# A change to a kernel

A Trainium2 kernel in raw Bass. Each change is traced through the code before it is run; then its result is given, and at the end why.

## The inputs

From the reference program:

~~~python
D_MODEL = 1024
BATCH = 1
SEQ = 1024
DEPTH = 2
DEC_BATCH = 8
DEC_SEQ = 8
PAST_LEN = 8192
PAGE_SIZE = 128
N_EVEN = (DEPTH + 1) // 2
N_ODD = DEPTH // 2
RET_HEADS = 4
RET_DK = D_MODEL // 16
RET_DV = D_MODEL // 8
RET_KEY = RET_HEADS * RET_DK
RET_VALUE = RET_HEADS * RET_DV
RET_CHUNK = 128
ROPE_BASE = 10000.0
LRU_WIDTH = D_MODEL // 2
LRU_BLOCKS = 8
LRU_BLOCK = LRU_WIDTH // LRU_BLOCKS
CONV_W = 4
LRU_C = 8.0
GLA_HEADS = 4
GLA_KEY = D_MODEL // 2
GLA_VALUE = D_MODEL
GLA_DK = GLA_KEY // GLA_HEADS
GLA_DV = GLA_VALUE // GLA_HEADS
GLA_RANK = 16
GLA_TAU = 16.0
GLA_CHUNK = 64
D_FF = 4 * D_MODEL
EPS = 1e-6
EVEN_IN = 2 * RET_KEY + 2 * RET_VALUE + 2 * LRU_WIDTH
EVEN_SPLITS = (RET_KEY, 2 * RET_KEY, 2 * RET_KEY + RET_VALUE, 2 * RET_KEY + 2 * RET_VALUE,
               2 * RET_KEY + 2 * RET_VALUE + LRU_WIDTH)
EVEN_MIX = RET_VALUE + LRU_WIDTH
ODD_IN = 2 * GLA_KEY + 2 * GLA_VALUE + GLA_RANK
kernel_name = 'hybrid_retention_rglru_gla_decode_step'
~~~

The reference program's inputs, by name, type and shape:

~~~text
x_prompt: float32 [1, 1024, 1024]
x_sample: float32 [8, 8, 1024]
state_ret: float32 [1, 8, 4, 64, 128]
state_lru: float32 [1, 8, 512]
state_conv: float32 [1, 8, 3, 512]
state_gla: float32 [1, 8, 4, 128, 256]
norm_mix: float32 [2, 1024]
norm_mlp: float32 [2, 1024]
norm_final: float32 [1024]
w_in_even: float32 [1, 1024, 2560]
w_out_even: float32 [1, 1024, 1024]
conv_w: float32 [1, 4, 512]
conv_b: float32 [1, 512]
lru_w_a: float32 [1, 8, 64, 64]
lru_b_a: float32 [1, 512]
lru_w_i: float32 [1, 8, 64, 64]
lru_b_i: float32 [1, 512]
lru_lambda: float32 [1, 512]
w_in_odd: float32 [1, 1024, 3088]
gla_w_gate2: float32 [1, 16, 512]
gla_b_gate: float32 [1, 512]
gla_norm: float32 [1, 256]
w_out_odd: float32 [1, 1024, 1024]
w_up: float32 [2, 1024, 4096]
w_down: float32 [2, 4096, 1024]
~~~

## The kernel

This version passes the check below. Parts that the changes do not touch are left out, as marked.

~~~python
from contextlib import ExitStack
import numpy as np
import concourse.bass as bass
from concourse import mybir
ALU = mybir.AluOpType
ACT = mybir.ActivationFunctionType
AX = mybir.AxisListType
F32 = mybir.dt.float32
F32R = mybir.dt.float32r
U32 = mybir.dt.uint32
P = 128
D = 1024
KT = D // P
SEQ = 1024
NS, LS = 8, 8
TS = NS * LS
T = SEQ + TS
# ... lines 18 to 21 left out
CHUNKS = [(c * CH, CH) for c in range(SEQ // CH)] + [(SEQ, TS)]
LAST = len(CHUNKS) - 1
RH, RDK, RDV = 4, 64, 128
HALF = RDK // 2
GH, GDK, GDV = 4, 128, 256
# ... lines 27 to 69 left out
G_OH = G_MASKS + TS + SLEVELS * TS // 2
G_RS = G_OH + NS
N_CSG = G_RS + TS
N_CST = max(N_CSA, N_CSG)
EORDER = [0, 1, 2, 3, 4, 5, LAST, 6, 7]
NORM_BANK = (3, 4, 5, 7)
def even_schedule():
    s = [("G", 0), ("G", 1)]
    between = {(2, 0): [("CONV", 0)], (3, 0): [("CONV", 1)], (3, 2): [("GATE", 0)], (4, 0): [("CONV", 2)],
# ... lines 79 to 81 left out
    for u in range(2, 16):
        for g in range(3):
            s += [("S", u, g)] + between.get((u, g), [])
    halves = [("S", 16 + i // 6, i // 2 % 3, i % 2) for i in range(24)]
    take = lambda n: [halves.pop(0) for _ in range(n)]
    s.append(("RA", EORDER[0]))
    for k, c in enumerate(EORDER):
        if k + 1 < len(EORDER):
            s.append(("RA", EORDER[k + 1]))
        if k < 6:
            s += take(1) + [("RB", c)] + take(1)
            if k == 3:
                s += [("RNM", 0, h) for h in range(RH)]
            s += take(2)
            if k == 2:
                s.append(("RN1", 0))
# ... lines 98 to 101 left out
        elif c == LAST:
# ... lines 103 to 105 left out
        else:
            s.append(("RB", c))
            s += [("RX", 2, 1), ("RX", 3, 1), ("RL", 0), ("RL", 1)] if k == 7 else [("RN1", 2), ("RL", 2), ("RL", 3)]
    s += [("RES",)] + [("RNM", 2, h) for h in range(RH)] + [("RT",)]
    return s
def odd_units():
    units = [("low",)] + [("q", 0), ("k", 0), ("v", 0, 0), ("v", 0, 1)]
    for h in range(1, GH):
        units += [("q", h), ("k", h)] + ([("r", h - 2)] if h > 1 else []) + [("v", h, 0), ("v", h, 1)]
    return units + [("r", t) for t in range(GH - 2, 2 * GH)]
UNITS = odd_units()
UNIT_AT = {u: n for n, u in enumerate(UNITS)}
# ... lines 118 to 123 stand in the diff
        own = groups(*[("r", t) for t in range(GH - 2, 2 * GH)])
        counts = [2, 2, 2, 2, 2, 2, 3, 1, 2]
# ... lines 126 to 132 stand in the diff
    if e >= 3 * GH:
        return [], []
    x = lambda *vs: [i for v in vs for i in (("X", e, v), ("XE", e, v))]
    q = lambda *vs: [("Q", e, v) for v in vs]
    if turn == 0:
        return x(6, 5), x(4)
    if turn == 1:
        return [("KD", e), ("DE", e)] + x(3, 2) + q(6), [("P", e)] + q(5)
    return x(1) + [("XE", e, 0)] + q(4, 3), q(2, 1, 0)
def odd_schedule():
    S = lambda unit: [("S", UNIT_AT[unit], g) for g in range(3)]
    low, q0, k0, v0, v1 = (S(u) for u in UNITS[:5])
    s = low + q0[:1] + [("GL",)] + q0[1:] + k0[:1] + [("L", 0, 0), ("L", 0, 1)] + k0[1:2] + [("SPA", 0, 0, 1), ("L", 0, 2)]
# ... lines 146 to 153 stand in the diff
            k = 9 * h + p
            e = 3 * h + p // 3
            turn = (p + 1) % 3
            prep = prepare(e + 2 if turn == 0 else e + 1, turn)
            last = k == len(PLACES) - 1
            half = [("S", u, g, part) for u, g in fill[p] for part in range(2)]
# ... lines 160 to 169 stand in the diff
                if lines is not None:
                    s.append(("L", h + 1, lines))
                if k + 1 == len(PLACES) - 1:
                    s += [("MIX", 0), ("MIX", 1)]
            if soft is not None:
                s.append(("SPD", h + 1, soft, soft + 1))
                if h == 0 and soft < 2:
                    s.append(("SPA", 1, soft + 1, soft + 2))
            norm = p % 3 == 0 and e > 0
# ... lines 179 to 190 stand in the diff
                elif not norm or len(half) > 1:
# ... lines 192 to 203 stand in the diff
            if p % 3 == 2 and not last:
                s.append(("GN1", h, p // 3))
            if lines is not None:
                s.append(("SPA", h + 1, lines, lines + 1))
    s += [("GNM", GH - 1, 2), ("MIX", 5), ("GN2", GH - 1, 2), ("GMIX",), ("MIX", 6), ("MIX", 7)]
    return s
def build(nc, xT, ws, prm_in, csa, csg, cs_in, wla, wli, wg2_in, st_ret, st_lru, st_conv, st_gla,
          yT, retp_o, rets_o, lru_o, conv_o, glap_o, glas_o, x_spill):
    ctx = ExitStack()
    with ctx:
# ... lines 214 to 222 left out
        GA = freed("GA", [P, 16, T])
        RA1 = sb("RA1", [P, 2, 8, T], F32R)
        EB = freed("EB", [P, 16, T])
# ... lines 226 to 236 left out
        ONES = sb("ONES", [P, P])
# ... lines 238 to 241 left out
        OD = sb("OD", [P, N_SMALL])
# ... lines 243 to 245 left out
        KM = [w.rearrange("p (b d) -> p b d", b=2) for w in (EV[0:TS, 2648:3160], EV[0:TS, 768:1280])]
        SM = EV[:, 1024:1368]
        MIXED = [4, 5, 6, 7, 0, 1, 2, 3]
        PS = ctx.enter_context(nc.psum_tensor("PS", [P, 8, 512], F32))
# ... lines 250 to 259 left out
        gemm_done, psum_free = sem("gemm_done"), sem("psum_free")
# ... lines 261 to 285 left out
        gl_high, gl_ready, x0_ready, gn_sum = sem("gl_high"), sem("gl_ready"), sem("x0_ready"), sem("gn_sum")
# ... lines 287 to 289 left out
        gkv_turned, gkv_copied, gsc_done, gsc_masked = sem("gkv_turned"), sem("gkv_copied"), sem("gsc_done"), sem("gsc_masked")
        gu_done, gs_updated, go_done, go_copied = sem("gu_done"), sem("gs_updated"), sem("go_done"), sem("go_copied")
        gn_sq, gn_ms, gn_log, gn_rs, gn_done = sem("gn_sq"), sem("gn_ms"), sem("gn_log"), sem("gn_rs"), sem("gn_done")
# ... lines 293 to 319 left out
        gKM = GA[0:TS, 6, 0:NS * GDK].rearrange("p (b d) -> p b d", b=NS)
        gscr = GA[:, 7:16, :].rearrange("p a t -> p (a t)")
        at = [0]
        def take(n):
            at[0] += n
            return gscr[:, at[0] - n:at[0]]
        gLV = [take(LEVELS * 384).rearrange("p (l n) -> p l n", l=LEVELS) for _ in range(2)]
        gSB = take(NS * GDV).rearrange("p (b d) -> p b d", b=NS)
        gKD = [take(384) for _ in range(2)]
# ... lines 329 to 332 left out
        rounded = RA1[:, :, :, :].rearrange("p a t n -> p (a t n)")[0:96, 7 * T + at[0]:]
        GLH, WGH = rounded[:, 0:T], rounded[:, T:T + GH * GDK]
        WG2 = OD[0:96, 0:512]
        gKVT = [OD[:, 1024:1408], OD[:, 1408:1792]]
        gSQ = OD[:, 1792:2560]
        gSC = [MK[:, 0:CH], MK[:, CH:2 * CH]]
        gSCS = MK[:, 2 * CH:2 * CH + TS]
# ... lines 340 to 362 left out
        def state(c, i=0, j=0):
            return {6: 14, 7: 15, LAST: 6 + 2 * i + j}.get(c, c)
        def states_before(item):
            return sum(i[0] == "RCU" or (i[0] == "RB" and i[1] < LAST) for i in even[:even.index(item)])
        def place(h, c):
            return PLACES.index((h, c))
# ... lines 369 to 372 left out
        def softened(e):
            h, g = divmod(e, 3)
            return next(nth(*i) for i in odd if i[0] == "SPD" and i[1] == h and i[2] <= g < i[3])
        def update(h, c, pair=0):
            return (2 * PAIRS + 4) * h + {6: 10, 7: 11, LAST: 6 + pair}.get(c, c)
        def updates_before(item):
            k = sum(i[0] == "B" for i in odd[:odd.index(item)])
            return update(*PLACES[k - 1], pair=PAIRS - 1) + 1
        N_AHEAD = sum(i[0] == "L" for i in odd[:odd.index(("B", 0, 0))])
# ... lines 382 to 391 left out
        def _(sp):
# ... lines 393 to 401 left out
            for w, src in enumerate((wla, wli)):
                for half in range(2):
                    sp.dma_start(LW[64 * half:64 * (half + 1), w, :, 64 * half:64 * (half + 1)],
                                 src[half]).then_inc(lw_loaded, 16)
# ... lines 406 to 418 left out
            sp.wait_ge(gp_stored, 16 * GH)
            sp.wait_ge(gsb_stored, 16 * GH)
        @block.gpsimd
        def _(pool):
            def parts(n, half, slot, first):
                pool.wait_ge(w_loaded[slot], 16 * half + 16)
                if not first:
                    pool.wait_ge(gemm_done, 6 * n - 6)
                nc.gpsimd.tensor_tensor(WH[:, slot, :], WR[:, slot, :], ZERO[:, 0:1].to_broadcast([P, 1024]),
                                        ALU.add).then_inc(w_high, 1)
# ... lines 429 to 440 left out
            for j in range(4):
                n = N_STEPS - 4 + j
                pool.wait_ge(w_loaded[n % 2], 16 * (n // 2) + 16)
                nc.gpsimd.tensor_tensor(RB[:, 0, j, 0:1024], WR[:, n % 2, :], ZERO[:, 0:1].to_broadcast([P, 1024]),
                                        ALU.add).then_inc(w_high, 1)
# ... lines 446 to 449 left out
        def _(pe):
            def mm(out, lhsT, rhs, start, stop):
                return nc.tensor.matmul(out, lhsT, rhs, start=start, stop=stop, skip_group_check=True)
# ... lines 453 to 473 left out
            def first_step(n, src, f, norm=None, after_two=False, order=range(KT), between=None):
                slot = n % 2
                pe.wait_ge(w_split, n + 1)
                for at, k in enumerate(order):
                    if at == 2 and between is not None:
                        between()
                    pe.wait_ge(h_low, 8 * f + at + 1)
                    for g, (s, size) in enumerate(GROUPS):
                        if at == 0 and n:
                            pe.wait_ge(psum_free, bank_free(n, g, 0, False, after_two))
                        out = PS[:, g, 0:size]
                        wh, wl = WH[:, slot, k * P:(k + 1) * P], WL[:, slot, k * P:(k + 1) * P]
                        hi, lo = src[:, 0, k, s:s + size], src[:, 1, k, s:s + size]
                        mm(out, wh, hi, at == 0, False)
                        mm(out, wh, lo, False, False)
                        last = mm(out, wl, hi, False, at == KT - 1)
                        if at == KT - 1:
                            last.then_inc(gemm_done, 2)
                if norm is not None:
                    rms(norm)
# ... lines 494 to 505 left out
            def mlp(n0, layer, parts_of, norm):
                def one(kind, c, j, n, slot, alow, after_two, parts_of=None, norm=None):
# ... lines 508 to 515 left out
                    for o in range(2):
                        for g in range(3):
                            group(n, slot, g, RA1, [4 * (c % 2) + k for k in range(FCH)], 4 * o,
                                  o=o, two=True, after_two=after_two or j > 0, signal=1)
                for m, (kind, c, j) in enumerate(MLP_HEAD):
                    one(kind, c, j, n0 + m, (n0 + m) % 2, 0, False, parts_of if m == 0 else None,
                        norm if m < 2 else None)
# ... lines 523 to 529 left out
            def last_down(n0):
                pe.wait_ge(a_low, 96 + 96)
                for g, (s, size) in enumerate(GROUPS):
                    for m in range(KT):
# ... lines 534 to 541 left out
                        for k in range(FCH):
                            at = (4 * (m % 2) + k) * P
                            wh, wl = RB[:, 0, m // 2, at:at + P], RB[:, 1, m // 2, at:at + P]
                            hi, lo = RA1[:, 0, 4 + k, s:s + size], RA1[:, 1, 4 + k, s:s + size]
                            mm(out, wh, hi, k == 0, False)
                            mm(out, wh, lo, False, False)
                            last = mm(out, wl, hi, False, k == FCH - 1)
# ... lines 549 to 552 left out
            def last_rms(g):
# ... lines 554 to 557 left out
                nc.tensor.matmul(PS[:, 7, 0:size], ONES[:, :], RS[:, s:s + size],
                                 start=True, stop=True).then_inc(ms_done, 1)
            def head_sum(item):
# ... lines 561 to 569 left out
                nc.tensor.matmul(PS[:, NORM_BANK[h], 0:size], ONES[:, :], NB[:, h, 0:size],
                                 start=True, stop=True).then_inc(rn_ms, 1)
            ident = CST[:, A_ID:A_ID + P]
            for item in even:
                kind = item[0]
                if kind in "GS":
                    u = item[1]
                    if u == 0:
                        first_step(0, RA0, 0)
                    else:
                        if len(item) == 4:
                            half = range(KT // 2 * item[3], KT // 2 * (item[3] + 1))
                            group(u, u % 2, item[2], RA0, half, half[0], part=item[3])
                            continue
# ... lines 584 to 603 left out
                elif kind == "RA":
# ... lines 605 to 625 left out
                    for j in range(2):
                        out = PS[0:n, 5, 2 * n * j:2 * n * (j + 1)].rearrange("p (h t) -> p h t", h=2)
                        last = mm(out, KN[:, j, s:s + n], X[:, 2 * j:2 * j + 2, s:s + n], j == 0, j == 1)
                    last.then_inc(sc_done, 1)
                elif kind == "RB":
# ... lines 631 to 638 left out
                    if 0 < c < LAST:
                        pe.wait_ge(s_updated, state(c))
                        for j in range(2):
                            out = PS[:, 6, 256 * j:256 * (j + 1)].rearrange("p (h t) -> p h t", h=2)
                            mm(out, SR[:, j, :], X[:, 2 * j:2 * j + 2, s:s + n], j == 0, False)
                    for h in range(RH):
                        last = mm(PS[:, 6, n * h:n * (h + 1)], kv[0:n, 256 + 128 * h:256 + 128 * (h + 1)],
                                  SC[k % 2][0:n, n * h:n * (h + 1)], c in (0, LAST) and h == 0, c < LAST and h == RH - 1)
                    if c == LAST:
                        continue
# ... lines 649 to 651 left out
                    for j in range(2):
                        last = mm(PS[:, 7, 256 * j:256 * (j + 1)], kv[:, 128 * j:128 * (j + 1)],
                                  kv[:, 256 + 256 * j:256 + 256 * (j + 1)], j == 0, j == 1)
                    last.then_inc(u_done, 1)
                elif kind == "RCO":
# ... lines 657 to 659 left out
                    by_head = PS[:, 6, 0:RH * TS].rearrange("p (h t) -> p h t", h=RH)
                    for b in (2 * i, 2 * i + 1):
                        for j in range(2):
                            last = mm(by_head[:, 2 * j:2 * j + 2, LS * b:LS * (b + 1)], RST[j][:, b, :],
                                      X[:, 2 * j:2 * j + 2, SEQ + LS * b:SEQ + LS * (b + 1)], False, b == NS - 1 and j == 1)
                    if i == PAIRS - 1:
                        last.then_inc(o_done, 1)
                elif kind == "RCU":
                    i, j = item[1:]
                    kv = KVT[EORDER.index(LAST) % 2]
                    pe.wait_ge(km_built, i + 1)
                    pe.wait_ge(s_updated, state(LAST, i, j))
                    if (i, j) == (0, 0):
                        pe.wait_ge(rn_log, before("RNM", item))
                    for b in range(2):
                        last = mm(PS[:, 7, 256 * b:256 * (b + 1)], KM[i % 2][:, b, 128 * j:128 * (j + 1)],
                                  kv[0:TS, 256 + 256 * j:256 + 256 * (j + 1)], b == 0, b == 1)
# ... lines 677 to 682 left out
            for m in range(N_OUT):
                n = B_EVEN_OUT + m
                if m == 0:
                    first_step(n, RA1, 1, order=MIXED, between=last_sums)
                else:
                    step(n, n % 2, RA1)
# ... lines 689 to 705 left out
            for item in odd:
                kind = item[0]
                if kind == "S":
                    u, g = item[1:3]
                    n = B_ODD_IN + u
                    if len(item) == 4:
                        half = range(KT // 2 * item[3], KT // 2 * (item[3] + 1))
                        group(n, n % 2, g, RB, half, half[0], part=item[3])
# ... lines 714 to 717 left out
                    elif g == 0:
                        first_step(n, RB, 3, 2, after_two=True)
                elif kind == "L":
# ... lines 721 to 728 left out
                    else:
                        pe.wait_ge(gs_updated, updates_before(item))
                        pe.wait_ge(gn_log, ahead("GNM", *item))
                    nc.tensor.matmul(PS[:, lg_bank(i), 0:size], WGH[:, GDK * h:GDK * (h + 1)], GLH[:, s:s + size],
                                     start=True, stop=True).then_inc(lg_done, 1)
                elif kind == "A":
                    h, c = item[1:]
                    k = place(h, c)
                    s, n = CHUNKS[c]
                    g = c // 3
                    e = 3 * h + g
                    loc = s - GROUPS[g][0]
                    pe.wait_ge(qk_ready, nth("P", e))
                    pe.wait_ge(psum_free, made(("v", h, 1), g))
# ... lines 743 to 748 stand in the diff
                    last.then_inc(gkv_turned, 1)
                    if k:
                        pe.wait_ge(gsc_masked, k)
                    flat = PS[:, 3:5, :].rearrange("p a b -> p (a b)")
                    nc.tensor.matmul(flat[0:n, 0:n], gK(h)[:, s:s + n], gQ(h)[:, s:s + n], start=True, stop=True)
                    score(h, c, range(SPLIT, LEVELS) if c < LAST else ())
                elif kind == "A2":
                    h, c = item[1:]
                    score(h, c, range(SPLIT) if c < LAST else range(SLEVELS)).then_inc(gsc_done, 1)
                elif kind == "B":
                    h, c = item[1:]
                    k = place(h, c)
# ... lines 761 to 763 left out
                    kvt = gKVT[k % 2]
                    pe.wait_ge(gkv_copied, k + 1)
# ... lines 766 to 768 left out
                    if c == LAST:
                        for v in range(2):
                            mm(PS[:, 6, 128 * v:128 * v + TS], kvt[0:TS, 128 * (v + 1):128 * (v + 2)], gSCS[0:TS, :],
                               v == 0, False)
                        continue
                    u = update(h, c)
                    if u:
                        pe.wait_ge(gs_updated, u)
                    if c:
                        for v in range(2):
                            mm(PS[:, 6, 128 * v:128 * (v + 1)], gST[:, 128 * v:128 * (v + 1)], gQD[e % 2][:, loc:loc + n],
                               v == 0, False)
                    for v in range(2):
                        last = mm(PS[:, 6, 128 * v:128 * (v + 1)], kvt[:, 128 * (v + 1):128 * (v + 2)], gSC[k % 2],
                                  c == 0 and v == 0, v == 1)
                    last.then_inc(go_done, 1)
                    if ahead("GNM", *item):
                        pe.wait_ge(gn_log, ahead("GNM", *item))
                    if ahead("L", *item):
                        pe.wait_ge(lg_read, ahead("L", *item))
                    mm(PS[:, 7, 0:256], kvt[:, 0:128], kvt[:, 128:384], True, True).then_inc(gu_done, 1)
                elif kind == "CO":
# ... lines 791 to 794 left out
                    for b in (2 * i, 2 * i + 1):
                        loc = SEQ - GROUPS[2][0] + LS * b
                        for v in range(2):
                            last = mm(PS[:, 6, 128 * v + LS * b:128 * v + LS * (b + 1)],
                                      gSB[:, b, 128 * v:128 * (v + 1)], gQD[e % 2][:, loc:loc + LS],
                                      False, v == 1 and b == NS - 1)
                    if i == PAIRS - 1:
                        last.then_inc(go_done, 1)
                elif kind == "CU":
                    h, i = item[1:]
                    kvt = gKVT[place(h, LAST) % 2]
# ... lines 806 to 825 stand in the diff
            last_down(B_MLP1)
        @block.scalar
        def _(act):
            count = [0]
            def link(ins):
                count[0] += 1
                ins.then_inc(act_step, 1)
                act.wait_ge(act_step, count[0])
            A = nc.scalar.activation
            def high(f, k, dst, gain):
# ... lines 836 to 849 left out
            def outputs(n0, f, gain, norm):
                for k in range(KT):
                    act.wait_ge(psum_free, 6 * (n0 + k + 1))
                    high(f, k, RB, gain)
                    square(norm, k, SQT)
                rstd(norm)
            def mlp(n0, layer, f, gain, norm):
                def one(n, v, tile):
                    for g, (s, size) in enumerate(GROUPS):
# ... lines 859 to 861 left out
                        A(RA1[:, 0, tile, s:s + size], TR[:, grp(g)], ACT.Copy).then_inc(a_high, 1)
# ... lines 863 to 874 left out
                for k in range(KT):
# ... lines 876 to 879 left out
                    square(norm, k, SQT)
                rstd(norm)
# ... lines 882 to 925 left out
            for item in even:
# ... lines 927 to 971 left out
                elif kind == "RA":
# ... lines 973 to 977 left out
                    if k > 1:
                        then = EORDER[k - 2]
                        act.wait_ge(o_done, k - 1)
                        act.wait_ge(u_done, state(then, PAIRS - 1, 1) + 1)
# ... lines 982 to 985 left out
                elif (kind == "RB" and item[1] < LAST) or item == ("RCO", PAIRS - 1):
                    c = item[1] if kind == "RB" else LAST
# ... lines 988 to 1013 left out
                elif kind == "RH":
                    if item[1] == 4:
                        act.wait_ge(gemm_done, 6 * B_EVEN_OUT)
                    high(1, item[1], RA1, None)
                elif kind == "RL":
                    h = item[1]
                    act.wait_ge(gated, RH + h + 1)
                    A(RA1[:, 0, h, 0:768], X[:, h, 0:768], ACT.Copy).then_inc(early_high, 1)
                elif kind == "RES":
# ... lines 1023 to 1025 left out
                    act.wait_ge(s_updated, 2 * PAIRS + 8)
                    act.dma_start(retp_o, SR[:, :, :].rearrange("p a d -> p (a d)")).then_inc(stored, 16)
                elif kind == "RT":
# ... lines 1029 to 1031 left out
                    for h in range(RH):
                        act.wait_ge(mix_done, h + 1)
                        A(RA1[:, 0, h, 768:T], X[:, h, 768:T], ACT.Copy).then_inc(h_high, 1)
# ... lines 1035 to 1044 left out
            for item in odd:
# ... lines 1046 to 1051 left out
                elif kind == "SPA":
                    h, g0, g1 = item[1:]
                    cols = slice(GROUPS[g0][0], GROUPS[g1 - 1][0] + GROUPS[g1 - 1][1])
                    act.wait_ge(lg_read, nth("L", h, g1 - 1))
# ... lines 1056 to 1090 left out
                elif kind == "A":
# ... lines 1092 to 1095 left out
                    if k > 1:
                        then = PLACES[k - 2]
                        act.wait_ge(go_done, k - 1)
                        act.wait_ge(gu_done, update(*then, pair=PAIRS - 1) + 1)
                    A(gKVT[k % 2][0:n, :], PS[0:n, 5, 0:384], ACT.Copy).then_inc(gkv_copied, 1)
# ... lines 1101 to 1104 left out
                    if c == 1 and h:
                        act.wait_ge(gs_updated, update(h - 1, 7) + 1)
                        act.dma_start(glap_o[h - 1], gST).then_inc(gp_stored, 16)
                elif (kind == "B" and item[2] < LAST) or (kind == "CO" and item[2] == PAIRS - 1):
# ... lines 1109 to 1115 left out
                    if c == 6:
                        act.wait_ge(gs_updated, update(h, LAST, PAIRS - 1) + 1)
                        act.dma_start(glas_o[h], gSB).then_inc(gsb_stored, 16)
                elif kind == "GN1":
# ... lines 1120 to 1124 left out
                    A(gSQ.rearrange("p (v t) -> p v t", v=2)[:, :, 0:size], X[:, 2 * h:2 * h + 2, s:s + size],
                      ACT.Square).then_inc(gn_sq, 1)
                elif kind == "GNM":
                    h, g = item[1:]
                    size = GROUPS[g][1]
                    act.wait_ge(gn_ms, 3 * h + g + 1)
                    A(gSQ[:, 0:size], PS[:, 7, 0:size], ACT.Ln, bias=EPST[:, 0:1], scale=1.0 / GDV).then_inc(gn_log, 1)
                    act.wait_ge(gn_log, 3 * h + g + 1)
                    A(gSQ[:, 0:size], gSQ[:, 0:size], ACT.Exp, scale=-0.5).then_inc(gn_rs, 1)
# ... lines 1134 to 1139 left out
                elif kind == "MIX":
                    k = item[1]
                    if k == 0:
                        act.wait_ge(gsc_done, len(PLACES))
                        act.wait_ge(gkv_turned, len(PLACES))
                        act.wait_ge(gu_done, update(GH - 1, LAST, PAIRS - 1) + 1)
                        act.wait_ge(gmix_done, 18)
                    if k == 6:
                        act.wait_ge(gs_updated, update(GH - 1, 7) + 1)
                        act.dma_start(glap_o[GH - 1], gST).then_inc(gp_stored, 16)
# ... lines 1150 to 1159 left out
        def _(dve):
# ... lines 1161 to 1178 left out
            def add_square(r, k, SQ):
# ... lines 1180 to 1184 left out
                V.tensor_tensor(RS[:, :], RS[:, :], SQ, ALU.add).then_inc(square_used, 1)
            def project(n, g, dst, norm):
                s, size = GROUPS[g]
                dve.wait_ge(rs_ready, 3 * norm + g + 1)
                dve.wait_ge(gemm_done, 6 * n + 2 * (g + 1))
                V.tensor_tensor(dst, PS[:, bank(n, g), 0:size], RS[:, s:s + size], ALU.mult).then_inc(psum_free, 2)
            def outputs(n0, turn, f, gain, norm, at):
                for m in range(N_OUT):
                    dve.wait_ge(xr_loaded[m], 16 * (turn + 1))
                    for g, (s, size) in enumerate(GROUPS):
                        dve.wait_ge(gemm_done, 6 * (n0 + m) + 2 * (g + 1))
                        V.tensor_tensor(X[:, m, s:s + size], PS[:, g, 0:size], EB[:, at(m), s:s + size],
                                        ALU.add).then_inc(psum_free, 2)
# ... lines 1198 to 1202 left out
            def mlp(n0, layer, f, gain, norm):
                def up(n, v, tile, first):
                    for g, (s, size) in enumerate(GROUPS):
                        if first:
                            dve.wait_ge(rs_ready, 3 * (norm - 1) + g + 1)
# ... lines 1208 to 1212 left out
                    for g, (s, size) in enumerate(GROUPS):
                        dve.wait_ge(a_high, v + g + 1)
                        V.tensor_tensor(RA1[:, 1, tile, s:s + size], TR[:, grp(g)],
                                        RA1[:, 0, tile, s:s + size].bitcast(F32), ALU.subtract).then_inc(a_low, 1)
                def down(n, j, last=False):
                    for o in range(2):
                        for g, (s, size) in enumerate(GROUPS):
# ... lines 1220 to 1222 left out
                            V.tensor_tensor(x, PS[:, g, 0:size], x, ALU.add).then_inc(psum_free, 1)
# ... lines 1224 to 1247 left out
            def last_add(g, m):
# ... lines 1249 to 1252 left out
                V.tensor_tensor(RS[:, grp(g)], RS[:, grp(g)], TR[:, 384 * (m % 2):384 * (m % 2) + size],
                                ALU.add).then_inc(square_used, 1)
# ... lines 1255 to 1258 left out
            def last_down(n0):
                for g, (s, size) in enumerate(GROUPS):
                    for m in range(KT):
# ... lines 1262 to 1265 left out
                        V.tensor_tensor(X[:, m, grp(g)], PS[:, q % 7, 0:size], X[:, m, grp(g)],
                                        ALU.add).then_inc(psum_free, 1)
# ... lines 1268 to 1276 left out
            V.memset(ONES[:, :], 1.0).then_inc(consts_set, 1)
            V.memset(EPST[:, 0:1], EPS).then_inc(consts_set, 1)
            V.memset(EPST[:, 1:2], 1.0).then_inc(consts_set, 1)
            def first_add(k):
# ... lines 1281 to 1283 left out
                V.tensor_tensor(RS[:, :], RS[:, :], EB[:, 8 + k, :], ALU.add).then_inc(square_used, 1)
# ... lines 1285 to 1334 left out
            for item in even:
# ... lines 1336 to 1371 left out
                elif kind == "L1":
# ... lines 1373 to 1377 left out
                    V.scalar_tensor_tensor(X[:, f, :], EB[:, 12 + f, :], 1.0, X[:, f, :], ALU.add, ALU.mult).then_inc(l1_dve, 1)
# ... lines 1379 to 1394 left out
                elif kind == "ROPE":
                    w = item[1]
                    first, second = EB[:, 2 * w, :], EB[:, 2 * w + 1, :]
# ... lines 1398 to 1423 left out
                elif kind == "RA":
                    c = item[1]
                    mask_scores(c)
                    if c == LAST:
# ... lines 1428 to 1431 left out
                elif kind == "RB" and item[1] < LAST:
                    u = state(item[1])
                    dve.wait_ge(u_done, u + 1)
                    for h in range(RH):
                        rows, j = slice(64 * (h % 2), 64 * (h % 2 + 1)), h // 2
                        at = 256 * j + 128 * (h % 2)
                        last = V.scalar_tensor_tensor(SR[rows, j, :], SR[rows, j, :], CST[rows, A_GC + j:A_GC + j + 1],
                                                      PS[rows, 7, at:at + 128], ALU.mult, ALU.add)
# ... lines 1440 to 1444 left out
                elif kind == "RCU":
                    i, j = item[1:]
                    u = state(LAST, i, j)
                    dve.wait_ge(u_done, u + 1)
                    for half in range(2):
                        rows = slice(64 * half, 64 * (half + 1))
                        pair = PS[rows, 7, :].rearrange("p (b n) -> p b n", b=2)[:, :, 128 * half:128 * (half + 1)]
                        last = V.scalar_tensor_tensor(RST[j][rows, 2 * i:2 * i + 2, :], RST[j][rows, 2 * i:2 * i + 2, :],
                                                      CST[rows, A_GC + 2 + j:A_GC + 3 + j], pair, ALU.mult, ALU.add)
                        if half == 0:
# ... lines 1455 to 1457 left out
                    if j == 1 and i + 2 < PAIRS:
# ... lines 1459 to 1472 left out
                elif kind == "RH":
                    low(1, item[1], RA1, None, MIXED.index(item[1]))
# ... lines 1475 to 1496 left out
            for item in odd:
                kind = item[0]
                if kind == "S" and item[3:] != (0,):
                    u, g = item[1:3]
                    n = B_ODD_IN + u
                    if UNITS[u][0] == "r":
# ... lines 1503 to 1508 left out
                        if j in RING:
                            waiting.append(j)
# ... lines 1511 to 1522 left out
                elif kind == "L":
# ... lines 1524 to 1528 left out
                    V.tensor_scalar(gSP(h)[:, s:s + size], PS[:, lg_bank(i), 0:size], prm(C_BG + h), -1.0, ALU.add,
                                    ALU.mult).then_inc(lg_read, 1)
                elif kind == "SPD":
                    h, g0, g1 = item[1:]
                    cols = slice(GROUPS[g0][0], GROUPS[g1 - 1][0] + GROUPS[g1 - 1][1])
                    dve.wait_ge(lg_soft, nth("SPA", *item[1:]))
                    link(V.scalar_tensor_tensor(gSP(h)[:, cols], gSP(h)[:, cols], 0.0, gB(h)[:, cols], ALU.max, ALU.add))
                    for c in range(3 * g0, 3 * g1):
                        s, n = CHUNKS[c]
                        keep = ONES[:, 0:n] if c < LAST else CST[:, G_RS:G_RS + TS]
                        if c == LAST:
                            dve.wait_ge(csg_loaded, 16)
                        last = V.tensor_tensor_scan(gB(h)[:, s:s + n], keep, gSP(h)[:, s:s + n], 0.0, ALU.mult, ALU.add)
# ... lines 1542 to 1546 left out
                elif kind == "KD":
                    e = item[1]
                    h, g = divmod(e, 3)
# ... lines 1550 to 1563 left out
                elif kind == "X":
                    e, v = item[1:]
                    h, g = divmod(e, 3)
# ... lines 1567 to 1574 left out
                elif kind == "P":
                    e = item[1]
                    h, g = divmod(e, 3)
# ... lines 1578 to 1587 left out
                elif kind == "Q":
                    e, v = item[1:]
                    h, g = divmod(e, 3)
# ... lines 1591 to 1604 left out
                elif kind == "A2":
                    h, c = item[1:]
                    k = place(h, c)
                    n = CHUNKS[c][1]
                    levels, col = (LEVELS, G_MASK) if c < LAST else (SLEVELS, G_MASKS)
# ... lines 1610 to 1614 left out
                    scores = gSCS[0:n, :] if c == LAST else gSC[k % 2]
# ... lines 1616 to 1629 left out
                    if c == LAST:
                        kvt = gKVT[k % 2]
                        dve.wait_ge(gkv_copied, k + 1)
                        V.tensor_tensor(gKM, kvt[0:TS, 0:GDK].unsqueeze(1).to_broadcast([TS, NS, GDK]),
                                        CST[0:TS, G_OH:G_OH + NS].unsqueeze(2).to_broadcast([TS, NS, GDK]),
                                        ALU.mult).then_inc(gkm_built, 1)
                elif kind == "B" and item[2] < LAST:
                    h, c = item[1:]
                    u = update(h, c)
                    dve.wait_ge(gu_done, u + 1)
                    if c == 0:
                        if h:
                            dve.wait_ge(gp_stored, 16 * h)
                        V.tensor_copy(gST, PS[:, 7, 0:256]).then_inc(gs_updated, 1)
                    else:
                        dve.wait_ge(gs_updated, u)
                        V.scalar_tensor_tensor(gST, gST, GDEC[:, c:c + 1], PS[:, 7, 0:256],
                                               ALU.mult, ALU.add).then_inc(gs_updated, 1)
                elif kind == "CU":
                    h, i = item[1:]
                    dve.wait_ge(gu_done, update(h, LAST, i) + 1)
# ... lines 1651 to 1663 stand in the diff
                elif kind == "GN2":
                    h, g = item[1:]
                    dve.wait_ge(gn_rs, 3 * h + g + 1)
                    for v in range(2):
                        x = X[:, 2 * h + v, grp(g)]
                        last = V.scalar_tensor_tensor(x, x, prm(C_GN + v), gSQ[:, 0:GROUPS[g][1]], ALU.mult, ALU.mult)
                        if v == 0:
                            step(last)
                    settle()
                    last.then_inc(gn_done, 1)
                    dve.wait_ge(gn_done, 3 * h + g + 1)
                elif kind == "MIX":
                    k = item[1]
                    if k == 3:
                        dve.wait_ge(gsb_stored, 16 * GH)
                    if k == 6:
                        dve.wait_ge(go_done, len(PLACES))
                        dve.wait_ge(gp_stored, 16 * GH)
                    low(4, k, RA1, None)
# ... lines 1683 to 1691 left out
def constants():
# ... lines 1693 to 1700 left out
    ts = np.arange(TS)
# ... lines 1702 to 1704 left out
    for h in range(RH):
# ... lines 1706 to 1708 left out
        a[0:TS, A_MASKS + TS * h:A_MASKS + TS * (h + 1)] = scale * np.exp(-(ts % LS + 1)[:, None] * lg[h]) * same
    a[:, A_DQ:A_DQ + CH] = np.exp((i + 1)[None] * lg_part)
    a[:, A_DQS:A_DQS + TS] = np.exp((ts % LS + 1)[None] * lg_part)
    a[:, A_DK:A_DK + CH] = scale * np.exp((CH - 1 - i)[None] * lg_part)
    a[:, A_DKS:A_DKS + TS] = scale * np.exp((LS - 1 - ts % LS)[None] * lg_part)
    a[0:TS, A_OH:A_OH + NS] = ts[:, None] // LS == np.arange(NS)[None]
# ... lines 1715 to 1723 left out
    for n, col, levels in ((CH, G_MASK, LEVELS), (TS, G_MASKS, SLEVELS)):
# ... lines 1725 to 1728 left out
    g[0:TS, G_OH:G_OH + NS] = ts[:, None] // LS == np.arange(NS)[None]
    g[:, G_RS:G_RS + TS] = (ts % LS != 0)[None]
# ... lines 1731 to 1734 left out
def weight_stream(w_in_even, w_out_even, w_in_odd, w_out_odd, w_up, w_down):
    d = [0]
    for width in (256, 256, 512, 512, 512, 512):
        d.append(d[-1] + width)
# ... lines 1739 to 1748 left out
    parts.append(mlp(0))
# ... lines 1750 to 1753 left out
    first = {"q": lambda h: 128 * h, "k": lambda h: 512 + 128 * h, "v": lambda h, e: 1024 + 256 * h + 128 * e,
             "r": lambda t: 2048 + 128 * t}
    cols = [low] + [w[:, first[u[0]](*u[1:]):][:, :128] for u in UNITS[1:]]
# ... lines 1757 to 1761 left out
def kernel(**inputs):
# ... lines 1763 to 1765 left out
    x = np.concatenate([a["x_prompt"].reshape(SEQ, D), a["x_sample"].reshape(TS, D)])
# ... lines 1767 to 1773 left out
    wg2 = np.zeros((96, GH * GDK), np.float32)
# ... lines 1775 to 1787 left out
    outs = {"yT": (KT, P, T), "retp_o": (P, 256), "rets_o": (2, P, NS * P), "lru_o": (P, 4, 9), "conv_o": (P, 4, 9, 3),
            "glap_o": (GH, P, 256), "glas_o": (GH, P, NS, 256)}
    nc = bacc.Bacc("TRN2", target_bir_lowering=False, num_devices=1, dynamic_dma_scratch_size=1024)
    arrays = {k: np.ascontiguousarray(v) for k, v in arrays.items()}
    args = [nc.dram_tensor(k, v.shape, F32, kind="ExternalInput").ap() for k, v in arrays.items()]
    args += [nc.dram_tensor(k, s, F32, kind="ExternalOutput").ap() for k, s in outs.items()]
    args.append(nc.dram_tensor("x_spill", (P, KT, T), F32, kind="Internal").ap())
# ... lines 1795 to 1805 left out
~~~

## The check

Each version is built for the chip and then run in the instruction-level simulator with its race detector on. The run must end, and the outputs must be finite and agree with the reference within bounds. A version can fail by a data race, a semaphore race, a deadlock, NaN or inf, wrong values, a read of memory that it has not written, or a refusal by the build. The simulator fills memory that was never written with NaN and refuses most reads of bytes that still belong to an earlier tile.

## Change 1, to the kernel above

~~~diff
--- before.py
+++ after.py
@@ -118,6 +118,7 @@
 ORDER = [0, 1, 2, 3, 4, 5, 8, 6, 7]
 PLACES = [(h, c) for h in range(GH) for c in ORDER]
 PAIRS = NS // 2
+CU_BANK = (7, 5, 7, 5)
 def fillers(h):
     groups = lambda *units: [(UNIT_AT[u], g) for u in units for g in range(3)]
     if h == GH - 1:
@@ -126,7 +127,7 @@
     else:
         own = groups(("q", h + 1), ("k", h + 1)) + (groups(("r", h - 1)) if h else [])
         own += groups(("v", h + 1, 0), ("v", h + 1, 1))
-        counts = [1, 2, 1, 2, 1, 1, 3, 2, 2] if h else [1, 1, 1, 1, 1, 1, 2, 2, 2]
+        counts = [1, 2, 1, 2, 1, 2, 3, 2, 1] if h else [1, 1, 1, 1, 1, 1, 3, 2, 1]
     assert len(own) == sum(counts)
     return [[own.pop(0) for _ in range(n)] for n in counts]
 def prepare(e, turn):
@@ -146,8 +147,8 @@
     s += k0[2:] + [("SPD", 0, 0, 1), ("SPA", 0, 1, 3)] + v0[:1]
     first = [part for turn in range(3) for part in prepare(0, turn)]
     s += first[0] + first[1] + v0[1:2] + first[2] + [("SPD", 0, 1, 3)] + v0[2:] + first[3] + v1[:1] + first[4]
-    s += [("L", 1, 0), ("L", 1, 1)] + v1[1:2] + first[5] + [("L", 1, 2)] + v1[2:]
-    s += [("A", 0, 0), ("A2", 0, 0)] + prepare(1, 0)[0] + prepare(1, 0)[1] + [("SPA", 1, 0, 1)]
+    s += [("L", 1, 0), ("L", 1, 1)] + v1[1:2] + first[5]
+    s += [("A", 0, 0), ("A2", 0, 0), ("L", 1, 2)] + v1[2:] + prepare(1, 0)[0] + prepare(1, 0)[1] + [("SPA", 1, 0, 1)]
     for h in range(GH):
         fill = fillers(h)
         for p, c in enumerate(ORDER):
@@ -160,10 +161,8 @@
             take = lambda n: [half.pop(0) for _ in range(min(n, len(half)))]
             soft = lines = None
             if h < GH - 1:
-                if h == 0:
-                    soft, lines = {0: 0, 1: 1, 2: 2}.get(p), None
-                else:
-                    soft, lines = {2: 0, 3: 1, 5: 2}.get(p), {1: 0, 2: 1, 4: 2}.get(p)
+                soft = {2: 0, 5: 1, 8: 2}.get(p)
+                lines = {1: 0, 4: 1, 7: 2}.get(p) if h else None
             if not last:
                 s += [("A",) + PLACES[k + 1]] + take(1)
                 s.append(("A2",) + PLACES[k + 1])
@@ -179,12 +178,12 @@
             if c == LAST:
                 if len(half) > 3:
                     s += take(1)
-                s += prep[0] + [("B", h, c)]
+                s.append(("B", h, c))
                 for i in range(PAIRS):
                     s += [("CO", h, i), ("CU", h, i)] + take(1)
                     if i == 1:
-                        s += prep[1]
-                s += half + [("GNM", h, 1)]
+                        s += prep[0]
+                s += half + [("GNM", h, 1)] + prep[1]
             else:
                 if last:
                     s += [("MIX", 3)] + take(2) + [("MIX", 4)]
@@ -192,12 +191,12 @@
                     s += take(1)
                 if p % 3 == 1 and k > 1:
                     s.append(("GN2",) + divmod(e - 1, 3))
-                s += prep[0] + [("B", h, c)]
+                s += ([] if norm else prep[0]) + [("B", h, c)]
                 if last:
                     s.append(("GN1", h, 2))
                 s += half
                 if norm:
-                    s.append(("GNM",) + divmod(e - 1, 3))
+                    s += [("GNM",) + divmod(e - 1, 3)] + prep[0]
                 s += prep[1]
                 if k + 1 == len(PLACES) - 1:
                     s.append(("MIX", 2))
@@ -743,6 +742,8 @@
                     pe.wait_ge(csg_loaded, 16)
                     if k:
                         pe.wait_ge(gkv_copied, k)
+                    if c == 7:
+                        pe.wait_ge(gs_updated, update(h, LAST, PAIRS - 1) + 1)
                     nc.tensor.transpose(PS[0:n, 5, 0:128], gKD[e % 2][:, loc:loc + n], ident)
                     for v in range(2):
                         last = nc.tensor.transpose(PS[0:n, 5, 128 * (v + 1):128 * (v + 2)], gV(v)[:, s:s + n], ident)
@@ -806,20 +807,30 @@
                     if i == 0:
                         pe.wait_ge(gkm_built, h + 1)
                         pe.wait_ge(gn_log, ahead("GNM", *item))
-                    pe.wait_ge(gs_updated, update(h, LAST, i))
+                    if i == 1:
+                        pe.wait_ge(gkv_copied, place(h, LAST) + 2)
+                    else:
+                        pe.wait_ge(gs_updated, update(h, LAST, max(i - 1, 0)))
                     for j in range(2):
-                        last = mm(PS[:, 7, 256 * j:256 * (j + 1)], gKM[:, 2 * i + j, :], kvt[0:TS, 128:384], j == 0, j == 1)
+                        last = mm(PS[:, CU_BANK[i], 256 * j:256 * (j + 1)], gKM[:, 2 * i + j, :], kvt[0:TS, 128:384], j == 0, j == 1)
                     last.then_inc(gu_done, 1)
                 elif kind == "GNM":
                     h, g = item[1:]
                     size = GROUPS[g][1]
-                    pe.wait_ge(gn_sum, 3 * h + g + 1)
-                    pe.wait_ge(gs_updated, updates_before(item))
-                    nc.tensor.matmul(PS[:, 7, 0:size], ONES[:, :], gSQ[:, 0:size], start=True, stop=True).then_inc(gn_ms, 1)
+                    if (h, g) != (GH - 1, 2):
+                        pe.wait_ge(gn_sum, 3 * h + g + 1)
+                        pe.wait_ge(gs_updated, update(h, LAST, PAIRS - 2) + 1 if g == 1 else updates_before(item))
+                        nc.tensor.matmul(PS[:, 7, 0:size], ONES[:, :], gSQ[:, 0:size], start=True, stop=True).then_inc(gn_ms, 1)
+            def last_head_sum():
+                pe.wait_ge(gn_sq, 3 * GH)
+                pe.wait_ge(gs_updated, update(GH - 1, 7) + 1)
+                for v in range(2):
+                    last = nc.tensor.matmul(PS[:, 7, 0:320], ONES[:, :], gSQ[:, 384 * v:384 * v + 320], start=v == 0, stop=v == 1)
+                last.then_inc(gn_ms, 1)
             for m in range(N_OUT):
                 n = B_ODD_OUT + m
                 if m == 0:
-                    first_step(n, RA1, 4)
+                    first_step(n, RA1, 4, between=last_head_sum)
                 else:
                     step(n, n % 2, RA1)
             mlp(B_MLP1, 1, 5, 3)
@@ -1651,13 +1662,15 @@
                     for j in range(2):
                         b = 2 * i + j
                         last = V.scalar_tensor_tensor(gSB[:, b, :], gSB[:, b, :], GDEC[:, 8 + b:9 + b],
-                                                      PS[:, 7, 256 * j:256 * (j + 1)], ALU.mult, ALU.add)
+                                                      PS[:, CU_BANK[i], 256 * j:256 * (j + 1)], ALU.mult, ALU.add)
                         if j == 0:
                             step(last)
                     settle()
                     last.then_inc(gs_updated, 1)
                 elif kind == "GN1":
                     h, g = item[1:]
+                    if (h, g) == (GH - 1, 2):
+                        continue
                     size = GROUPS[g][1]
                     dve.wait_ge(gn_sq, 3 * h + g + 1)
                     V.tensor_tensor(gSQ[:, 0:size], gSQ[:, 0:size], gSQ[:, 384:384 + size], ALU.add).then_inc(gn_sum, 1)
~~~

### Trace

1. Hunks in order.
- `CU_BANK = (7, 5, 7, 5)` is added.
- Filler counts change for heads 0 to 2.
- `("L", 1, 2)` moves behind `A2(0,0)`.
- `soft` moves to places 2, 5, 8 and `lines` to 1, 4, 7.
- In the `LAST` place prep[0] moves behind pair 1 and prep[1] behind GNM; in norm places prep[0] moves behind GNM.
- PE `A` with c == 7 gains a wait on `gs_updated`.
- CU writes banks 7/5 with new waits.
- GNM (h,1) waits for fewer updates, and GNM (3,2) moves into `last_head_sum`, inside `first_step`.
- DVE reads `CU_BANK[i]`, and `GN1(3,2)` is skipped on DVE.

2. Counts. The list `[1, 2, 1, 2, 1, 2, 3, 2, 1]` sums to 15 = 5 units × 3 groups. The h = 0 list sums to 12 = 4 × 3. The assert holds.

3. CU pair 0, head 0. `update(0, LAST, i)` is 6 + i. Pair 0 waits `gs_updated >= 6`, which is B(0,5)'s read of bank 7 finished, and `gn_log` for the earlier GNMs. Bank 7 is free.

4. CU pair 1 writes bank 5, where the transposes of A(h,6) were put just before, since place 6 issues `A` of `PLACES[k + 1]`. Does anything still read them? `pe.wait_ge(gkv_copied, place(h, LAST) + 2)` equals place(h,6) + 1, so ACT's copy of A(h,6) is complete. That copy is the bank's last reader.

5. Pair 2 waits `update(h, LAST, 1)` = 7, so update 6 (pair 0, bank 7) is complete. Pair 3 waits for 8, so update 7 (pair 1, bank 5) is complete. The two `start` flags in one bank fall on j = 0 only. On the Trainium skill's PSUM page a first matmul clears the bank's bits and a later one overwrites where they are clear; j = 1 uses the other 256 columns and so overwrites. DVE reads the same `CU_BANK[i]`.

6. Who next writes bank 5? A(h,7), at place 7. It waits `update(h, LAST, 3) + 1` = 10, so pair 3's read is over. DVE's CU items stand earlier in its stream than anything of place 7, so no cycle arises from that wait.

7. GNM (h,1) writes bank 7 after `update(h, LAST, 2) + 1` = 9, that is after pair 2. Pair 3 is in bank 5. B(h,6) then waits `gs_updated` 10 and `gn_log`, so bank 7 is handed on in order.

8. L at places 4 and 7. At place 7 the preceding B is (h, LAST), so `updates_before` gives `update(h, LAST, 3) + 1`, and `gn_log` covers GNM(h,1). B(h,6) waits `lg_read`. Place 4 works the same way with B(h,3) and GNM(h,0). `L(1,2)` now follows A2(0,0). `lg_bank` is not printed, so a meeting with banks 3 to 5 cannot be settled from the text. `N_AHEAD` stays 6, as L(1,2) still precedes B(0,0).

9. SPD and preparation. Group 0 of head h+1 is softened at place 2 and first prepared at place 5 (turn 0, e + 2 = 3h + 3). Group 1: place 5, prepared from place 8. Group 2: place 8, prepared from place 2 of the next head. SPA precedes each: for h = 0 before the loop over places for group 0 and at the previous soft place for groups 1 and 2, for h > 0 at the end of places 1, 4, 7. Every SPD stands before its first use.

10. Moved prep. P for (h+1,0) stays in place 6, and A(h+1,0) comes at place 8. P for (h,1) stays in place 0, and A(h,3) comes at place 2. KD writes `gKD[e % 2]` of the other parity, later than before. GNM has no branch printed on DVE, so the DVE X and KD items meet no new wait there. ACT's GNM needs only PE and an earlier GN1.

11. The fillers again. For h ≥ 1 the order is q, k (6), r (3), v0 (3), v1 (3). Before, place 6 took indices 8 to 10; now it takes 9 to 11, so v0 group 2 falls in place 6. For h = 0 indices 6 to 8 give the same result. PE reads `gV(v)[:, s:s + n]`, with no head index, and A(h,7) reads columns 896 to 1023 at place 7. Does the new projection overwrite them first?

12. Place 6 by hand: six halves. take(1) behind A takes g0 first; `len(half) > 3` takes g0 second; the pairs take g1 first, g1 second, g2 first, g2 second. DVE's projection of group 2 therefore stands directly behind CU pair 3. Formerly the GEMM followed A(h,7) on PE, and the tensor-engine page of the Trainium skill has matmuls complete in program order, so `gemm_done` covered the read. That cover is gone.

13. What remains is a DVE wait such as one on `gkv_turned` in the S branch. Its non-r lines (1511 to 1522) are left out. If one is there, does it hang? DVE would stall behind CU 3. PE goes on to GNM(h,1), whose GN1 is from place 5, then A(h,7), needing `gs_updated` 10 (already given) and ACT's copy of A(h,6). The transposes run and DVE resumes. So a wait by group does not hang; without one, this is a race.

14. `last_head_sum`. It waits `gn_sq` 12, and ACT's GN1 counts 12. `gSQ[:, 384*v:384*v+320]` matches ACT's layout with v = 2 of 384 and size 320. Bank 7 is free after `update(3, 7) + 1`, and B(3,6) had already waited for GNM(3,1)'s `gn_log`. The two matmuls accumulate in bank 7, the open groups in banks 0 to 2.

15. Cycle there? `first_step` needs `h_low` for k = 0 and 1, from MIX 0 and 1, scheduled at place 34. ACT's GNM(3,2) then receives `gn_ms` 12, GN2 follows, and MIX 5 to 7 feed positions 5 to 7. PE reaches the sum after two k's. `w_split`'s increment is left out. The even layer passes `between=last_sums` in the same form, and nothing printed adds a DVE item behind GN2 that k = 0 and 1 need.

16. The skipped GN1 removes `gn_sum`'s 12th increment, and PE's matching wait is guarded by `(h, g) != (GH - 1, 2)`. ACT overwrites `gSQ` with Ln only after `gn_ms` 12, which follows PE's reads.

17. Weighing. The bank, semaphore and ordering changes that are printed all close. The riskiest new access is the projection of v0 group 2 into `gV(0)` ahead of A(h,7). Its ordering line is among those left out; a group-wise wait there fits the schedule without a cycle, and its absence would be a data race. `lg_bank` is a second unseen point. For CU pair 1 in bank 5 the closing line is `pe.wait_ge(gkv_copied, place(h, LAST) + 2)`. A pass is expected by a narrow margin, with a data race on `gV` the likeliest failure.

Verdict before the run: it passes the check (chance of passing: 57 in 100).

### Result

The version failed with a data race.

~~~text
RaceCondition: Single-core race (core 0)
WRITE(GA) without proper synchronization with prior op READ(GA) which is PE instruction #7563, but this WRITE is only synchronized with PE instructions through #7560.
Prior Instruction I-6294 :  PE Matmult out=[dt.float32@PS_set+2688:[[4096, 128], [1, 128]]] in=[dt.float32@CST_set:[[1292, 128], [1, 128]], dt.float32@GA_set+5248:[[17408, 128], [1, 128]]] start_tensor_calc=True stop_tensor_calc=True is_transpose=True tile_size=(128, 128) tile_position=(0, 0) 
Current Instruction I-16023 : DVE TensorTensor out=[dt.float32@GA_set+5120:[[17408, 128], [1, 320]]] in=[dt.float32@PS_set+1024:[[4096, 128], [1, 320]], dt.float32@RS_set+768:[[1088, 128], [1, 320]]] op=AluOpType.mult  update:S[psum_free]+=2
~~~

## Trying a fix

Steps 11 and 12 found it. `GA_set+5120` is tile 4 from column 768, `gV(0)` group 2. PE #7563 reads `GA_set+5248`, column 896, in A(h,7)'s transpose, beyond #7560, where the write's cover ends. The new `counts` put this projection in place 6; it must follow that A.

~~~diff
--- before.py
+++ after.py
@@ -128,5 +128,5 @@
         own = groups(("q", h + 1), ("k", h + 1)) + (groups(("r", h - 1)) if h else [])
         own += groups(("v", h + 1, 0), ("v", h + 1, 1))
-        counts = [1, 2, 1, 2, 1, 2, 3, 2, 1] if h else [1, 1, 1, 1, 1, 1, 3, 2, 1]
+        counts = [1, 2, 1, 2, 1, 2, 2, 2, 2] if h else [1, 1, 1, 1, 1, 1, 2, 2, 2]
     assert len(own) == sum(counts)
     return [[own.pop(0) for _ in range(n)] for n in counts]
~~~

Both lists still sum to 15 and 12. Place 6 now ends with v0 group 1, and v0 group 2 starts place 7 behind A(h,7), so its `gemm_done` covers the transposes again. v1 group 0 stays in place 7, before A(h+1,0). The later heads, their r groups in place 5, `lg_bank` and `last_head_sum` may still hide a fault. The bank handovers that are printed close, so a pass is likely. Chance of passing: 80 in 100.

The patched version passed the check.

The run confirms that the two patched lists remove the race and hide no second fault that the check finds; the list for h = 0 is the one from before the change. The patched version was not run on a chip. It cures the fault by restoring the order. It gives up the third filler unit in place 6, and v0 group 2 and v1 group 1 come one place later. The extra unit in place 5 stays for h ≥ 1. No other printed place needs mending.

## Why change 1 failed

Engines run independently, and unsynchronised access to the same memory is a real hazard (the Trainium skill's overview). Before the change the GEMM of v0 group 2 came behind A(h,7) on PE. Matmuls complete in program order, so the `gemm_done` wait in `project` also implied that the transposes had read `gV(0)`.

A chip could be harmed as well: A(h,7) waits for CU pair 3's `gs_updated`, and DVE's write stands directly behind that update, so new values can replace the old before they are read (not run).

The trace in hindsight. Step 12 had the fault: "That cover is gone." Step 13 then asked for "a DVE wait such as one on `gkv_turned` in the S branch", showed only that such a wait would not hang, and step 17 turned that into a pass. An imagined wait protected the buffer. Step 17's sentence that the printed "bank, semaphore and ordering changes" all close was therefore false: step 12 had left open the printed move of the GEMM ahead of A(h,7).

The printed code already argued against relying on such a wait. `project` itself waits for `rs_ready` and `gemm_done`, and before the change the PE order of A(h,7) and the GEMM was enough, so no other wait was needed. The change moved the GEMM across A(h,7) without adding any DVE wait in its hunks. The verdict should have rested on those lines.

The index counts in steps 11 and 12 hold. The bank 5 and bank 7 hand-offs stand in the patched version as well and drew no complaint there.

To carry over. When a schedule change moves a GEMM ahead of the last PE read of the buffer its result will overwrite, check whether the `gemm_done` wait was also what ordered that read. If it was, another order that can be read in the code, such as a wait on the read or on something that comes after it, must replace it before the step can close.
